# A change to a kernel

A Trainium2 kernel in Tile for eight cores. Each change is traced through the code before it is run; then its result is given, and at the end why.

## The inputs

From the reference program:

~~~python
D_MODEL = 1024
BATCH = 1
SEQ = 512
DEPTH = 2
D_FF = 4 * D_MODEL
EPS = 1e-6
NEG_BIG = -1e30
M_HEADS = 4
M_DIM = D_MODEL // 16
M_WIDTH = M_HEADS * M_DIM
M_CONV = 4
M_CHUNK = 128
A_HEADS = 4
A_DIM = D_MODEL // 16
A_WIDTH = A_HEADS * 2 * A_DIM
ROT_DIM = A_DIM // 4
ROPE_THETA = 500000.0
Q_BLOCK = 128
H_HEADS = 4
H_DK = D_MODEL // 16
H_DV = D_MODEL // 16
H_WIDTH = H_HEADS * H_DV
H_CHUNK = 64
D_MIX = M_WIDTH + A_WIDTH + H_WIDTH
M_COLS = 4 * M_WIDTH + 2 * M_HEADS
A_COLS = 3 * A_WIDTH
H_COLS = 4 * H_WIDTH
D_IN = M_COLS + A_COLS + H_COLS
kernel_name = 'hymba_style_mlstm_diffattn_hgrn2'
_drawn_inputs = setup_float32
def setup_float32(seed: int = 0) -> dict:
    key = jax.random.key(0)
    ks = jax.random.split(key, 20)
    f32 = jnp.float32
    nrm = lambda k, shp, s: jax.random.normal(k, shp, f32) * s
    f_bias = jnp.broadcast_to(jnp.linspace(3.0, 6.0, M_HEADS, dtype=f32), (DEPTH, M_HEADS))
    mlstm_gate_b = jnp.stack([nrm(ks[4], (DEPTH, M_HEADS), 0.1), f_bias + nrm(ks[5], (DEPTH, M_HEADS), 0.1)], axis=1)
    return {
        'x': jax.random.normal(ks[0], (BATCH, SEQ, D_MODEL), f32),
        'norm1_g': 1.0 + nrm(ks[1], (DEPTH, D_MODEL), 0.02),
        'w_in': nrm(ks[2], (DEPTH, D_MODEL, D_IN), D_MODEL ** -0.5),
        'mlstm_conv_w': nrm(ks[3], (DEPTH, M_CONV, 2 * M_WIDTH), M_CONV ** -0.5),
        'mlstm_gate_b': mlstm_gate_b,
        'mlstm_norm_g': 1.0 + nrm(ks[6], (DEPTH, M_DIM), 0.02),
        'diff_q_norm_g': 1.0 + nrm(ks[7], (DEPTH, A_DIM), 0.02),
        'diff_k_norm_g': 1.0 + nrm(ks[8], (DEPTH, A_DIM), 0.02),
        'diff_lambda': nrm(ks[9], (DEPTH, 4, A_DIM), 0.1),
        'diff_subln_g': 1.0 + nrm(ks[10], (DEPTH, 2 * A_DIM), 0.02),
        'hgrn_lb_param': nrm(ks[11], (DEPTH, H_HEADS * H_DK), 1.0),
        'hgrn_norm_g': 1.0 + nrm(ks[12], (DEPTH, H_DV), 0.02),
        'w_out': nrm(ks[13], (DEPTH, D_MIX, D_MODEL), D_MIX ** -0.5),
        'norm2_g': 1.0 + nrm(ks[14], (DEPTH, D_MODEL), 0.02),
        'w_up': nrm(ks[15], (DEPTH, D_MODEL, D_FF), D_MODEL ** -0.5),
        'w_down': nrm(ks[16], (DEPTH, D_FF, D_MODEL), D_FF ** -0.5),
    }
def setup_float32(seed=0):
    import zlib
    import numpy as np
    out = dict(_drawn_inputs(seed))
    spreads = {}
    factors = {'mlstm_norm_g': 8.0,
     'diff_q_norm_g': 4.968,
     'diff_k_norm_g': 4.705,
     'diff_subln_g': 4.471,
     'hgrn_lb_param': 3.101,
     'hgrn_norm_g': 8.0}
    for name, (base, spread) in spreads.items():
        noise = np.random.default_rng([zlib.crc32(name.encode()), seed]).standard_normal(out[name].shape)
        drawn = base * np.exp(spread * noise) if base else spread * noise
        out[name] = __import__('jax').numpy.asarray(drawn.astype(out[name].dtype))
    for name, factor in factors.items():
        out[name] = (out[name] * factor).astype(out[name].dtype)
    return out
def setup_inputs():
    return {k: jnp.asarray(v).astype(jnp.bfloat16) for k, v in setup_float32(0).items()}
~~~

## The kernel

This version passes the check below. Parts that the changes do not touch are left out, as marked.

~~~python
import math
import ml_dtypes
import numpy as np
import concourse.bass as bass
import concourse.tile as tile
from concourse import mybir
AF = mybir.ActivationFunctionType
ALU = mybir.AluOpType
AX = mybir.AxisListType
BF = mybir.dt.bfloat16
F32 = mybir.dt.float32
G8 = [list(range(8))]
T = 512
EPS = 1e-6
DBG = None
LEVELS = [64, 32, 16, 8, 4, 2, 1]
def input_shard_spec():
    c8 = ("core_a", "core_b", "hbm")
    return {
        "w_out": (None, None, c8),
        "w_up": (None, None, c8),
        "w_down": (None, c8, None),
    }
def _consts():
# ... lines 25 to 69 left out
    c["F"] = np.concatenate([np.eye(128), inc], axis=1).astype(np.float32)
    return c
def kernel(tc, ins, outs):
    nc = tc.nc
    C = _consts()
    pid = nc.partition_id()
    h4 = pid % 4
    def dump(name, ap):
        if DBG is not None:
            shp = list(ap.shape)
            d = nc.dram_tensor("dbg_" + name, shp, ap.dtype)
            DBG.append(("dbg_" + name, shp))
            nc.sync.dma_start(out=d[:] if len(shp) == 2 else d[:, :, :], in_=ap)
    with tc.tile_pool(name="sb", bufs=1) as sb, tc.tile_pool(name="wk", bufs=2) as wk, tc.tile_pool(
        name="ps", bufs=8, space=bass.MemoryType.PSUM
    ) as ps, tc.manual_schedule(engines={mybir.EngineType.PE, mybir.EngineType.SP}):
        nc.scalar.preload_act_table_set("natural_log_exp_and_others")
        def pt(name):
            return ps.tile([128, 512], F32, name=name, tag="b")
        def ptb(name):
            return ps.tile([128, 1024], BF, name=name, tag="b")
        V, S, PE, POOL = nc.vector, nc.scalar, nc.tensor, nc.gpsimd
        def warm(n, p):
            for _ in range(n):
                PE.matmul(p[:], cid[:], filler[:], start=True, stop=True)
        x_ap = ins["x"]
        xin = sb.tile([128, 4, 1024], BF, name="xin", tag="part")
        xo = sb.tile([128, 4, 128], BF, name="xo")
        cid = sb.tile([128, 128], BF, name="cid")
        spg = sb.tile([8, 128], BF, name="spg")
        spo = sb.tile([4, 128], BF, name="spo")
# ... lines 101 to 104 left out
        sp = sb.tile([16, 128], BF, name="sp")
        nc.vector.memset(sp[:], 0.0)
        rowp = sb.tile([1, 768], BF, name="rowp")
        nc.gpsimd.memset(rowp[:], 0.0)
        win = [sb.tile([128, 8, 514], BF, name=f"win{l}") for l in range(2)]
        wo = [sb.tile([128, 8, 128], BF, name=f"wo{l}") for l in range(2)]
        wu = [sb.tile([128, 8, 512], BF, name=f"wu{l}") for l in range(2)]
        wd = [sb.tile([128, 4, 1024], BF, name=f"wd{l}") for l in range(2)]
        cA = sb.tile([128, 384], BF, name="cA")
        cB = sb.tile([128, 17 * 128], BF, name="cB")
        cT = cB[:, 0:2048].bitcast(F32)
        trif = sb.tile([128, 128], F32, name="trif")
        cT_d = nc.inline_tensor(C["T"], name="c_T")
        cA_d = nc.inline_tensor(C["A"], name="c_A")
        cB_d = nc.inline_tensor(C["B"], name="c_B")
        cF_d = nc.inline_tensor(C["F"], name="c_F")
        def load_win(l):
            w = ins["w_in"][l].rearrange("(k p) c -> p k c", p=128)
            def piece(dst, base, stride, n):
                nc.sync.dma_start(out=win[l][:, :, dst : dst + n], in_=w[:, :, bass.ds(h4 * stride + base, n)])
            return piece
        def load_win_a(l):
            piece = load_win(l)
            for j in (1, 0, 2):
                piece(128 * j, 1032 + 512 * j, 128, 128)
        def load_win_b(l):
            piece = load_win(l)
            for dst, base in (
                (0, 0), (64, 256), (192, 2824), (256, 768), (320, 3336), (386, 512), (450, 3080),
            ):
                piece(dst, base, 64, 64)
            piece(384, 1024, 1, 1)
            piece(385, 1028, 1, 1)
            piece(128, 2568, 64, 64)
        def load_rest(l):
            woap = ins["w_out"][l]
            nc.sync.dma_start(out=wo[l][:, 0:4, :], in_=woap[256:768, :].rearrange("(s p) c -> p s c", p=128))
            nc.sync.dma_start(out=wo[l][0:64, 4:8, :], in_=woap[0:256, :].rearrange("(s p) c -> p s c", p=64))
            nc.sync.dma_start(out=wo[l][64:128, 4:8, :], in_=woap[768:1024, :].rearrange("(s p) c -> p s c", p=64))
            nc.sync.dma_start(out=wu[l][:], in_=ins["w_up"][l].rearrange("(k p) c -> p k c", p=128))
            nc.sync.dma_start(out=wd[l][:], in_=ins["w_down"][l].rearrange("(k p) c -> p k c", p=128))
# ... lines 146 to 186 left out
        ones = sb.tile([128, 128], BF, name="ones")
        V.memset(ones[:], 1.0)
        filler = sb.tile([128, 512], BF, name="filler")
        POOL.memset(filler[:], 1.0)
        onesf = sb.tile([128, 128], F32, name="onesf")
        V.memset(onesf[:], 1.0)
        epst = sb.tile([128, 1], F32, name="epst")
        V.memset(epst[:], EPS)
        nrow = sb.tile([1, 512], F32, name="nrow")
        POOL.memset(nrow[:], -1e30)
        scol = sb.tile([128, 1], F32, name="scol")
        V.memset(scol[0:64, :], 1.0)
        V.memset(scol[64:128, :], 0.125)
        zr = sb.tile([128, 4], F32, name="zr")
# ... lines 201 to 203 left out
        gcol = sb.tile([128, 12], F32, name="gcol")
        V.tensor_copy(gcol[:, 0:8], p[:, 0:8])
        identf = sb.tile([128, 128], F32, name="identf")
        V.tensor_copy(identf[:], cid[:])
        sst = sb.tile([128, 4], F32, name="sst0")
        def first_stats(bs):
            for b in bs:
                xsq = wk.tile([128, 1024], BF, name="xsq", tag="xsq", bufs=1)
                S.activation(xsq[:], xin[:, b, :], AF.Square, accum_out=sst[:, b : b + 1])
        def x_tiles(nm, extra=(2, 2)):
            return [
                sb.tile([128, 8, 128 + extra[h]], F32, name=f"x{nm}h{h}", tag=f"xall{h}", bufs=2) for h in range(2)
            ]
        def xtok(xa, k, b):
            return bf(xa[b // 2])[:, k, 128 * (b % 2) : 128 * (b % 2) + 128]
        def bf(t):
            return t[:].bitcast(BF)
        xall = x_tiles("0")
        xres = sb.tile([128, 512], F32, name="xres0")
        def first_res():
            p = ptb("xot")
            for b in range(4):
                PE.transpose(p[:, b * 128 : (b + 1) * 128], xo[:, b, :], cid[:])
            PE.transpose(p[:, 512:516], spo[:], cid[0:4, 0:4])
            V.tensor_copy(xres[:], p[:, 0:512])
            V.tensor_copy(gcol[:, 8:12], p[:, 512:516])
        def first_x(xlo=None):
            first_stats((0, 1))
            for k in range(8):
# ... lines 233 to 236 left out
                for h in range(2):
                    ph = p[:, 256 * h : 256 * h + 256]
                    xh = bf(xall[h])[:, k, 0:256]
                    if xlo is not None or k % 4 == 3:
                        S.activation(xh, ph, AF.Copy, scale=g)
                    else:
                        V.tensor_scalar(xh, ph, g, None, op0=ALU.mult)
                    if xlo is not None:
                        V.scalar_tensor_tensor(xlo[h][:, k, :], ph, g, xh, op0=ALU.mult, op1=ALU.subtract)
                if xlo is None and k == 3:
                    first_stats((2,))
            first_stats((2, 3) if xlo is not None else (3,))
        pc = sb.tile([128, 16], F32, name="pc")
        rb = sb.tile([128, 768], F32, name="rb")
        nlam = sb.tile([128, 2], F32, name="nlam")
        dg = sb.tile([128, 2, 4, 128], BF, name="dg")
        def small_cols():
            p = ptb("spt")
            PE.transpose(p[:, 0:16], sp[:], cid[0:16, 0:16])
            V.tensor_copy(pc[:], p[:, 0:16])
        def small_rows(n):
            for a in range(0, n, 512):
                m = min(512, n - a)
                p = pt("rbp")
                PE.matmul(p[:, 0:m], ones[0:1, :], rowp[:, a : a + m], start=True, stop=True)
                S.copy(rb[:, a : a + m], p[:, 0:m])
        def params_a():
# ... lines 264 to 266 left out
            lp = sb.tile([128, 4, 64], F32, name="lp")
            rl = rb[:, 0:512].rearrange("p (a two d) -> p a two d", two=2, d=64)
            POOL.tensor_tensor(lp[:], rl[:, :, 0, :], rl[:, :, 1, :], op=ALU.mult)
            ls = sb.tile([128, 4], F32, name="ls")
# ... lines 271 to 279 left out
        def lower_bound(p0, p1, shape, nm):
            mx = sb.tile(shape, F32, name=nm + "mx")
            e = [sb.tile(shape, F32, name=f"{nm}e{i}") for i in range(2)]
# ... lines 283 to 289 left out
            lb = sb.tile(shape, F32, name=nm + "lb")
            V.tensor_tensor(lb[:], e[1][:], mx[:], op=ALU.mult)
            return lb, e[0], mx
        def rstd_act(out, in_, scale, eps=True):
            if eps:
                S.activation(out, in_, AF.Ln, scale=scale, bias=epst[0 : in_.shape[0], :])
            else:
                S.activation(out, in_, AF.Ln, scale=scale)
            S.activation(out, out, AF.Exp, scale=-0.5)
        def rstd_into(r, ss, power, hs=slice(0, 4)):
            S.activation(r[:, hs], ss[:, hs], AF.Ln, scale=1.0 / 1024, bias=epst[:])
            S.activation(r[:, hs], r[:, hs], AF.Exp, scale=power)
        def token_rstd(ss, nm, power):
            r = sb.tile([128, 4], F32, name="tr" + nm, tag="tr")
            rstd_into(r, ss, power)
            return r
        def diag4(cols, nm):
            d = sb.tile([128, 4, 128], F32, name="d4" + nm, tag="d4")
            V.tensor_tensor(
                d[:], identf[:].unsqueeze(1).to_broadcast([128, 4, 128]),
                cols[:].unsqueeze(2).to_broadcast([128, 4, 128]), op=ALU.mult,
            )
            return d[:].rearrange("p b t -> p (b t)")
        def rank_sum(xh, ss, h):
            n = xh.shape[2] - 128
            V.tensor_reduce(
                ss[:, 2 * h + 2 - n : 2 * h + 2], xh[:, :, 128:].rearrange("p r b -> p b r"), axis=AX.X, op=ALU.add
            )
        def project(p, w, c0, xa, h, extra=None):
            hs = slice(256 * h, 256 * h + 256)
            for k in range(8):
                PE.matmul(p[:, hs], w[:, k, c0 : c0 + 128], bf(xa[h])[:, k, 0:256], start=k == 0, stop=extra is None and k == 7)
                if extra is not None:
                    PE.matmul(p[:, hs], w[:, k, c0 : c0 + 128], extra[h][:, k, :], start=False, stop=k == 7)
        def project_tok(w, xa, b):
            p = pt("ptok")
            for k in range(8):
                PE.matmul(p[:, 0:322], xtok(xa, k, b), w[:, k, 192:514], start=k == 0, stop=k == 7)
            return p
        def row_cast(p, cols, b0, n):
            r = wk.tile([128, 8], BF, name="rhl", tag="rhl")
            V.tensor_copy(r[:, 0:n], cols[:, b0 : b0 + n])
            V.tensor_tensor(r[:, 4 : 4 + n], cols[:, b0 : b0 + n], r[:, 0:n], op=ALU.subtract)
            for i in range(2):
                d = wk.tile([128, n, 128], BF, name="rd", tag=f"rd{i}")
                V.tensor_tensor(
                    d[:], cid[:].unsqueeze(1).to_broadcast([128, n, 128]),
                    r[:, 4 * i : 4 * i + n].unsqueeze(2).to_broadcast([128, n, 128]), op=ALU.mult,
                )
                PE.matmul(p, ones[:], d[:].rearrange("p b t -> p (b t)"), start=i == 0, stop=i == 1)
        def row_tile(nm):
            return sb.tile([128, 512], F32, name="rs" + nm, tag="rs")
        def row_rstd(rc, rs, h):
            p = pt("prs")
            row_cast(p[:, 0:256], rc, 2 * h, 2)
            S.copy(rs[:, 256 * h : 256 * h + 256], p[:, 0:256])
        def out_t(tok, mixT, h):
            p = ptb("mt")
            for j in range(2):
                PE.transpose(p[:, j * 128 : (j + 1) * 128], tok[:, 2 * h + j, :], cid[:])
            V.tensor_copy(mixT[:, 256 * h : 256 * h + 256], p[:, 0:256])
        def mixer_a(l, xa, sst, tok, mixT, sfx, pre=None):
            w = win[l]
            xlo = None
            if l == 0:
                xlo = [sb.tile([128, 8, 256], BF, name=f"xlo{h}", tag=f"gath{h}") for h in range(2)]
# ... lines 356 to 359 left out
            e4 = sb.tile([128, 4], F32, name="e4" + sfx, tag="Ae4")
            ed = sb.tile([128, 4, 128], F32, name="ed" + sfx, tag="d4")
            us = [wk.tile([128, 512], F32, name="qu", tag="f0", bufs=2) for j in range(2)]
            sqs = [wk.tile([128, 512], BF, name="qsq", tag="qsq", bufs=2) for j in range(2)]
            t1s = [wk.tile([128, 512], F32, name="t1", tag="f1", bufs=2) for j in range(2)]
            t2s = [wk.tile([128, 512], F32, name="t2", tag="f2", bufs=2) for j in range(2)]
            rk = wk.tile([128, 512], F32, name="qr", tag="f3", bufs=1)
            qf = sb.tile([128, 512], F32, name="qf" + sfx, tag="Aqf")
            kf = sb.tile([128, 512], F32, name="kf" + sfx, tag="Akf")
            qs = sb.tile([128, 4, 2], F32, name="qs" + sfx, tag="Aqs")
            v = sb.tile([128, 4, 128], BF, name="v" + sfx, tag="Av")
            pgs = []
            def gains():
                for j in range(2):
                    pgs.append(wk.tile([128, 128], F32, name="pg", tag="pg", bufs=2))
                    POOL.tensor_scalar(pgs[j][:], perm, g0[j], None, op0=ALU.mult)
            def norm_eps(b0, b1):
                bs, n = slice(b0, b1), b1 - b0
                V.tensor_scalar(e4[:, bs], sst[:, bs], EPS / 1024, EPS * EPS, op0=ALU.mult, op1=ALU.add)
                V.tensor_tensor(
                    ed[:, bs, :], identf[:].unsqueeze(1).to_broadcast([128, n, 128]),
                    e4[:, bs].unsqueeze(2).to_broadcast([128, n, 128]), op=ALU.mult,
                )
            def copies(b0, b1, pk, pq):
                ts = slice(128 * b0, 128 * b1)
                for j, p_ in ((1, pk), (0, pq)):
                    S.copy(us[j][:, ts], p_[:, ts])
                    S.activation(sqs[j][:, ts], us[j][:, ts], AF.Square)
            def rope(b0, b1):
                bs, ts, n = slice(b0, b1), slice(128 * b0, 128 * b1), b1 - b0
                if n == 4:
                    mk, mq, rots = pt("mk")[:], pt("mq"), [pt("rot0")[:], pt("rot1")[:]]
                else:
                    mq, rot = pt("mq"), pt("rot")
                    mk, mq, rots = mq[:, 0:256], mq[:, 256:264], [rot[:, 0:256], rot[:, 256:512]]
                PE.matmul(mk, onesf[:], ed[:, bs, :].rearrange("p b t -> p (b t)"), start=True, stop=False)
                PE.matmul(rots[1], pgs[1][:], us[1][:, ts], start=True, stop=True)
                PE.matmul(mk, bo, sqs[1][:, ts], start=False, stop=True)
                rstd_act(rk[:, ts], mk, 1.0, eps=False)
                PE.matmul(rots[0], pgs[0][:], us[0][:, ts], start=True, stop=True)
                for b in range(b0, b1):
                    PE.matmul(mq[:, 2 * (b - b0) : 2 * (b - b0) + 2], sqs[0][:, b * 128 : (b + 1) * 128], bo[:, 0:128:64], start=True, stop=True)
                V.tensor_tensor(
                    qs[:, bs, :], mq[:, 0 : 2 * n].rearrange("p (b c) -> p b c", c=2),
                    e4[:, bs].unsqueeze(2).to_broadcast([128, n, 2]), op=ALU.add,
                )
                rstd_act(qs[:, bs, :], qs[:, bs, :], 1.0, eps=False)
                for j in (1, 0):
                    t1, t2 = t1s[j], t2s[j]
                    V.scalar_tensor_tensor(t1[:, ts], us[j][:, ts], g0[j], cosT[:, ts], op0=ALU.mult, op1=ALU.mult)
                    V.tensor_tensor(t2[:, ts], rots[j], sinT[:, ts], op=ALU.mult)
                    V.tensor_tensor((qf, t1)[j][:, ts], t1[:, ts], t2[:, ts], op=ALU.add)
                    if j == 1:
                        V.tensor_tensor(kf[:, ts], t1[:, ts], rk[:, ts], op=ALU.mult)
            def project_v(b0, b1, pv):
                for b in range(b0, b1):
                    for k in range(8):
                        PE.matmul(
                            pv[:, b * 128 : (b + 1) * 128], xtok(xa, k, b), w[:, k, 256:384],
                            start=k == 0, stop=k == 7,
                        )
                for b in range(b0, b1):
                    S.activation(v[:, b, :], pv[:, b * 128 : (b + 1) * 128], AF.Copy, scale=rc[:, b : b + 1])
            low = []
            def scores(i, idle=0):
                n = (i + 1) * 128
                e = [wk.tile([128, 512 if i > 1 else 256], BF, name="e", tag=f"e{i // 2}", bufs=4) for c in range(2)]
                mx = wk.tile([128, 2], F32, name="mx", tag="mx", bufs=4)
                sm = wk.tile([128, 2], F32, name="sm", tag="sm", bufs=4)
                if i < 2:
                    if not low:
                        low.extend(pt("psc") for c in range(2))
                    s = [p[:, 128 * i : 128 * i + n] for p in low]
                else:
                    s = [pt("psc")[:, 0:n] for c in range(2)]
                for c in range(2):
                    warm(idle * (1 - c), low[0] if i < 2 else None)
                    cb = 64 * c
                    PE.matmul(s[c], qf[cb : cb + 64, i * 128 : n], kf[cb : cb + 64, 0:n], start=True, stop=False)
                    PE.matmul(s[c][:, i * 128 : n], cid[:], neg, start=False, stop=True)
                    V.tensor_reduce(mx[:, c : c + 1], s[c], axis=AX.X, op=ALU.max, negate=True)
                    V.tensor_tensor(mx[:, c : c + 1], mx[:, c : c + 1], qs[:, i, c : c + 1], op=ALU.mult)
                for c in range(2):
                    S.activation(
                        e[c][:, 0:n], s[c], AF.Exp, bias=mx[:, c : c + 1], scale=qs[:, i, c : c + 1], accum_out=sm[:, c : c + 1]
                    )
                return e, sm
            def weights(i, sm):
                V.reciprocal(sm[:], sm[:])
                dgs = wk.tile([128, 2, 128], BF, name="dgr", tag="dgr", bufs=3)
                V.tensor_scalar(dgs[:, 0, :], cid[:], sm[:, 0:1], None, op0=ALU.mult)
                V.tensor_scalar(dgs[:, 1, :], cid[:], sm[:, 1:2], nlam[:, l : l + 1], op0=ALU.mult, op1=ALU.mult)
                return dgs
            def values(i, es, sm, idle=0):
                n = (i + 1) * 128
# ... lines 455 to 461 left out
                at = wk.tile([128, 512], BF, name="at", tag="at")
                if i % 2 == 0:
                    S.copy(at[:, 0:n], ap_[:, 0:n])
                else:
                    V.tensor_copy(at[:, 0:n], ap_[:, 0:n])
                o = pt("po")
                for j in range(i + 1):
                    PE.matmul(o[:, 0:128], at[:, j * 128 : (j + 1) * 128], v[:, j, :], start=j == 0, stop=j == i)
                osq = wk.tile([128, 128], F32, name="osq", tag="f4")
                ss = wk.tile([128, 1], F32, name="ss", tag="ss")
                S.activation(osq[:], o[:, 0:128], AF.Square, accum_out=ss[:])
                rstd_act(ss[:], ss[:], 1.0 / 128)
                V.scalar_tensor_tensor(
                    tok[:, i, :], o[:, 0:128], ss[:], rb[:, 512 + 128 * l : 640 + 128 * l], op0=ALU.mult, op1=ALU.mult
                )
            if l == 0:
# ... lines 478 to 480 left out
                        project(p_, w, c0, xa, h, xlo)
                first_res()
                rc = sb.tile([128, 4], F32, name="rc0a", tag="rc")
                rstd_into(rc, sst, -0.5)
                norm_eps(0, 4)
                params_a()
                gains()
                copies(0, 4, pk, pq)
                rope(0, 4)
                project_v(0, 4, pt("pv"))
                sc1 = scores(1, 4)
                sc0 = scores(0)
            else:
                (pq, pk), rc, rs_in = pre
                gains()
                norm_eps(0, 2)
                copies(0, 2, pk, pq)
                rope(0, 2)
                pv = pt("pv")
                project_v(0, 2, pv)
                rs_in()
                rank_sum(xa[1], sst, 1)
                rstd_into(rc, sst, -0.5, slice(2, 4))
                norm_eps(2, 4)
                project(pk, w, 128, xa, 1)
                project(pq, w, 0, xa, 1)
                copies(2, 4, pk, pq)
                sc1 = scores(1)
                rope(2, 4)
                sc0 = scores(0)
                project_v(2, 4, pv)
            sc3 = scores(3)
            sc2 = scores(2)
            values(1, *sc1)
            values(0, *sc0)
            out_t(tok, mixT, 0)
            values(3, *sc3)
            values(2, *sc2)
        def mixer_b(l, xa, sst, tok, mixT, sfx, pre=None):
            w = win[l]
            cmask2 = cB[:, 1536:1920].rearrange("p (a t) -> p a t", a=12)
            negm = cB[:, 2048:2176]
            def st(shape, dt, nm, **kw):
                return sb.tile(shape, dt, name=nm + sfx, tag="B" + nm, **kw)
            G = st([128, 4, 130], F32, "G")
            L3 = st([128, 4, 64], F32, "L3")
            vh = st([128, 4, 2, 65], BF, "vh")
            gi = st([128, 4, 2], F32, "gi")
            AT = st([128, 2, 2, 128], BF, "AT")
            nrc = st([128, 4], F32, "nrc")
            ub = st([128, 516], BF, "ub")
            POOL.memset(vh[:, :, :, 64:65], 1.0)
            POOL.memset(ub[:, 0:3], 0.0)
            def tok_post(b, p):
                rcb = rc[:, b : b + 1]
                V.tensor_scalar(nrc[:, b : b + 1], rcb, -1.0, None, op0=ALU.mult)
                S.activation(L3[:, b, :], p[:, 0:64], AF.Exp, scale=nrc[:, b : b + 1])
                S.activation(G[:, b, :], p[:, 64:194], AF.Copy, scale=rcb)
            def tok_rest(b, p):
                S.activation(
                    vh[:, b, :, 0:64], p[:, 194:322].rearrange("p (a d) -> p a d", a=2), AF.Copy, scale=rc[:, b : b + 1]
                )
# ... lines 543 to 546 left out
            def forget(b0, b1):
                bs, n = slice(b0, b1), b1 - b0
                e = L3[:, bs, :]
                bh = lambda t: t[:].rearrange("p j h d -> p h j d")[:, b0 // 2 : b1 // 2]
                hj = lambda t: t.rearrange("p (h j) d -> p h j d", j=2)
                V.tensor_scalar(e, e, 1e17, None, op0=ALU.min)
                if l == 0:
                    S.activation(ld[:, bs, :], e, AF.Ln, bias=1.0)
                    V.tensor_scalar(bh(lh), hj(ld[:, bs, :]), -1.0, None, op0=ALU.mult)
                    for h in range(b0 // 2, b1 // 2):
                        V.scalar_tensor_tensor(
                            ll[:, :, h, :], ld[:, 2 * h : 2 * h + 2, :], -1.0, lh[:, :, h, :], op0=ALU.mult, op1=ALU.subtract
                        )
                else:
                    V.tensor_tensor(l2[:, bs, :], e, lbr[0][:].unsqueeze(1).to_broadcast([128, n, 64]), op=ALU.mult)
                    S.activation(e, e, AF.Ln, bias=1.0)
# ... lines 563 to 575 left out
            def gates(b0, b1):
                bs, n = slice(b0, b1), b1 - b0
                V.tensor_tensor(gi[:, bs, :], G[:, bs, 128:130], gb.unsqueeze(1).to_broadcast([128, n, 2]), op=ALU.add)
                fx = gi[:, bs, 1]
                V.scalar_tensor_tensor(ax[:, bs], fx, -1.0, fx, op0=ALU.mult, op1=ALU.max)
                S.activation(ax[:, bs], ax[:, bs], AF.Exp, scale=-1.0)
                S.activation(ax[:, bs], ax[:, bs], AF.Ln, bias=1.0)
                V.scalar_tensor_tensor(lfm[:, bs], fx, 0.0, ax[:, bs], op0=ALU.min, op1=ALU.subtract)
                c0 = max(b0, 1)
                V.tensor_tensor_scan(
                    lfc[:, c0:b1], lfm[:, c0 - 1 : b1 - 1], zr[:, c0:b1], lfc[:, c0 - 1 : c0], op0=ALU.add, op1=ALU.add
                )
            def gate_sum(b0, b1):
                bs = slice(b0, b1)
                pF = pt("pF")
                PE.matmul(pF[:, bs], trif[:], lfm[:, bs], start=True, stop=False)
                PE.matmul(pF[:, bs], onesf[:], lfc[:, bs], start=False, stop=True)
                V.tensor_copy(Fc[:, bs], pF[:, bs])
                V.tensor_tensor(gc[:, bs], gi[:, bs, 0], Fc[:, bs], op=ALU.subtract)
                V.tensor_scalar(gk[:, bs], gc[:, bs], -math.log(32.0), None, op0=ALU.add)
            def gate_max(b0, b1):
                pr = pt("pr")
                for b in range(b0, b1):
                    PE.transpose(pr[0:1, 128 * b : 128 * b + 128], gc[:, b : b + 1], identf[:])
                ts = slice(128 * b0, 128 * b1)
                V.tensor_tensor_scan(
                    mrow[:, ts], pr[0:1, ts], nrow[:, ts], 0.0 if b0 == 0 else mrow[:, 128 * b0 - 1 : 128 * b0], op0=ALU.max, op1=ALU.max
                )
            xqf = wk.tile([128, 2, 256], F32, name="xqf", tag="f2", bufs=2)
            def hgrn_in(h):
                ts = slice(256 * h, 256 * h + 256)
                for a in range(2):
                    ps_ = slice(64 * a, 64 * a + 64)
                    V.tensor_tensor(xqf[64 * h : 64 * h + 64, a, :], pqf[ps_, ts], rs[ps_, ts], op=ALU.mult)
            def conv_in(h):
                V.tensor_tensor(
                    ub[:, 3 + 256 * h : 259 + 256 * h], pm[:, 256 * h : 256 * h + 256], rs[:, 256 * h : 256 * h + 256], op=ALU.mult
                )
            def conv(h):
                for j in range(4):
                    PE.matmul(
                        pcv[:, 256 * h : 256 * h + 256], dg[:, l, j, :], ub[:, j + 256 * h : j + 256 * h + 256], start=j == 0, stop=j == 3
                    )
            sgo = st([128, 4, 64], F32, "sgo")
            sgg = st([128, 4, 64], F32, "sgg")
            def out_gates():
                th = st([128, 4, 128], F32, "th")
                S.activation(th[:], G[:, :, 0:128], AF.Tanh, scale=0.5)
                V.scalar_tensor_tensor(
                    sgo[:], th[:, :, 0:64], 1.0, rb[:, 64 * l : 64 * l + 64].unsqueeze(1).to_broadcast([128, 4, 64]), op0=ALU.add, op1=ALU.mult
                )
                V.scalar_tensor_tensor(sgg[:], th[:, :, 64:128], 1.0, xg[:], op0=ALU.add, op1=ALU.mult)
            if l == 0:
# ... lines 629 to 632 left out
                rc = sb.tile([128, 4], F32, name="rc0b", tag="rc")
                rstd_into(rc, sst, -0.5)
                rs = row_tile("0")
                for h in range(2):
# ... lines 637 to 659 left out
                first_res()
            else:
                (pm, pqf), rc, x_in = pre
                rs = row_tile("1")
                row_rstd(rc, rs, 0)
                ptoks = [project_tok(w, xa, b) for b in range(2)]
                x_in()
                conv_in(0)
                hgrn_in(0)
                tok_post(0, ptoks[0])
                tok_rest(0, ptoks[0])
                tok_post(1, ptoks[1])
                rank_sum(xa[1], sst, 1)
                rstd_into(rc, sst, -0.5, slice(2, 4))
                tok_rest(1, ptoks[1])
                forget(0, 2)
# ... lines 676 to 700 left out
            tc_ = wk.tile([128, 512], F32, name="tc", tag="f1", bufs=2)
# ... lines 702 to 705 left out
                hgrn_in(0)
            hgrn_in(1)
            tq = wk.tile([128, 2, 256], F32, name="tq", tag="f2", bufs=2)
            S.activation(tq[:], xqf[:], AF.Tanh, scale=0.5)
            q2 = st([128, 256], BF, "q2")
            k2 = st([128, 256], BF, "k2")
            V.scalar_tensor_tensor(kb[:], tc_[64:128, :], 1.0, pcv[64:128, :], op0=ALU.add, op1=ALU.mult)
            V.scalar_tensor_tensor(qk[:], tc_[0:64, :], 1.0, pcv[0:64, :], op0=ALU.add, op1=ALU.mult)
            V.scalar_tensor_tensor(q2[:], tq[:, 0, :], 1.0, xqf[:, 0, :], op0=ALU.add, op1=ALU.mult)
            if l == 0:
                V.tensor_scalar(k2[:], tq[:, 1, :], -0.25, 0.25, op0=ALU.mult, op1=ALU.add)
            else:
                V.tensor_scalar(k2[:], tq[:, 1, :], omc[1], omc[0], op0=ALU.mult, op1=ALU.add)
            E = st([128, 2, 8, 128], BF, "E")
            EC = st([128, 256], BF, "EC")
            def decay(j):
                ea, eb = pt("ea"), pt("eb")
                cols_b = 512 if j == 0 else 1024
                for dst, co in ((ea, 0), (eb, cols_b)):
                    for t_ in (lh, ll):
                        PE.matmul(
                            dst[:], t_[:, j, :, :].rearrange("p h d -> p (h d)"), cB[:, co : co + 512], start=t_ is lh, stop=t_ is ll
                        )
                S.activation(E[:, j, 0:4, :], ea[:].rearrange("p (a t) -> p a t", a=4), AF.Exp)
                S.activation(E[:, j, 4:8, :], eb[:].rearrange("p (a t) -> p a t", a=4), AF.Exp)
            W = []
            def weight(j):
                w_ = sb.tile([128, (4 - j) * 128], F32, name=f"W{j}" + sfx, tag=("rs2", "act", "BW2", "BW3")[j])
                S.activation(w_[:], spot[j], AF.Exp, scale=-1.0, bias=gk[:, j : j + 1])
                W.append(w_)
            Ps = []
            def scores(j):
                n = (4 - j) * 128
                s = pt("pS")
                PE.matmul(s[:, 0:n], kb[:, 128 * j : 128 * j + 128], qk[:, 128 * j :], start=True, stop=True)
                P = st([128, 512], BF, f"P{j}")
                V.tensor_tensor(P[:, 0:n], s[:, 0:n], W[j][:], op=ALU.mult)
                Ps.append(P)
            decay(0)
            ec = pt("ec")
            SUF, INC = cB[:, 896:1024], cB[:, 1408:1536]
            for h, j, mats in (
                (0, 0, ((0, SUF), (1, ones[:]))),
                (0, 1, ((1, SUF),)),
                (1, 0, ((2, INC),)),
                (1, 1, ((3, INC), (2, ones[:]))),
            ):
                hs = slice(64 * h, 64 * h + 64)
                terms = [(t_, c, m) for c, m in mats for t_ in (lh, ll)]
                for n, (t_, c, m) in enumerate(terms):
                    PE.matmul(
                        ec[hs, j * 128 : j * 128 + 128], t_[:, c % 2, c // 2, :], m, start=n == 0, stop=n == len(terms) - 1
                    )
            S.activation(EC[:], ec[:, 0:256], AF.Exp)
            gate_max(0 if l == 0 else 2, 4)
            decay(1)
            out_gates()
            pM = [pt(f"pM{i}") for i in range(3)]
            spot = [pM[0][:, 0:512], pM[1][:, 0:384], pM[2][:, 0:256], pM[1][:, 384:512]]
            for j in range(4):
                PE.matmul(spot[j], ones[0:1, :], mrow[:, 128 * j :], start=True, stop=False)
                PE.matmul(spot[j][:, 0:128], cid[:], negm, start=False, stop=True)
            pmc = pt("pmc")
            for b in range(4):
                PE.matmul(pmc[:, b : b + 1], mrow[:, 128 * b : 128 * b + 128], ones[0:1, 0:1], start=True, stop=True)
            enm = st([128, 4], F32, "enm")
            V.tensor_tensor(enm[:], pmc[:, 0:4], Fc[:], op=ALU.add)
# ... lines 773 to 778 left out
            X = st([128, 2, 8, 128], BF, "X")
            qv = q2[:].rearrange("p (j t) -> p j t", j=2)
            kv = k2[:].rearrange("p (j t) -> p j t", j=2)
            for li, m in enumerate(LEVELS):
                eng = POOL if m in (16, 2) else V
                for side, src in ((0, kv), (1, qv)):
                    sl = lambda a: a.rearrange("p j (b s m) -> p j b s m", s=2, m=m)[:, :, :, side, :]
                    eng.tensor_tensor(sl(X[:, :, li, :]), sl(E[:, :, li, :]), sl(src), op=ALU.mult)
            V.tensor_tensor(X[:, 0, 7, :], E[:, 0, 7, :], kv[:, 0, :], op=ALU.mult)
            V.tensor_tensor(X[:, 1, 7, :], E[:, 1, 7, :], qv[:, 1, :], op=ALU.mult)
            XC = st([64, 256], BF, "XC")
            XQ = st([64, 256], BF, "XQ")
            V.tensor_tensor(XC[:], EC[0:64, :], k2[0:64, :], op=ALU.mult)
            V.tensor_tensor(XQ[:], EC[64:128, :], q2[64:128, :], op=ALU.mult)
            def intra(h):
# ... lines 794 to 797 left out
                for j in range(2):
                    PE.matmul(pav[0:64, j, 64:128], X[hs, j, 0, 0:64], X[hs, j, 0, 64:128], start=True, stop=True)
                    for b in (0, 64):
                        PE.matmul(
                            pav[b : b + 32, j, b + 32 : b + 64], X[hs, j, 1, b : b + 32], X[hs, j, 1, b + 32 : b + 64],
                            start=True, stop=True,
                        )
                    for li in range(6):
                        for b in range(0, 128, 32):
                            bs = slice(b, b + 32)
                            if li < 5:
                                a_, b_ = X[hs, j, 2 + li, bs], X[hs, j, 2 + li, bs]
                            else:
                                a_, b_ = kv[hs, j, bs], qv[hs, j, bs]
                            PE.matmul(pdv[bs, j, li, :], a_, b_, start=True, stop=True)
                md = wk.tile([128, 2, 6, 32], BF, name="md", tag="f5", bufs=2)
                V.tensor_tensor(
# ... lines 815 to 817 left out
                cd = wk.tile([128, 2, 32], F32, name="cd", tag="f6", bufs=2)
                V.tensor_reduce(cd[:], md[:].rearrange("p j a t -> p j t a"), axis=AX.X, op=ALU.add)
                for a in range(4):
                    bs = slice(32 * a, 32 * a + 32)
                    (POOL if a % 2 else V).tensor_copy(AT[bs, h, :, bs], cd[bs, :, :])
                S.copy(AT[0:64, h, :, 64:128], pav[0:64, :, 64:128])
                S.copy(AT[0:32, h, :, 32:64], pav[0:32, :, 32:64])
                S.copy(AT[64:96, h, :, 96:128], pav[64:96, :, 96:128])
            OB = st([128, 6, 128], BF, "OB")
            def inter(h):
                hs = slice(64 * h, 64 * h + 64)
                pb = pt("pB")
                PE.matmul(pb[:, 0:128], X[hs, 0, 7, :], X[hs, 1, 7, :], start=True, stop=True)
                S.copy(OB[:, h, :], pb[:, 0:128])
            def cross():
                pb2 = pt("pB2")
                for s in range(2):
                    PE.matmul(pb2[:, 256 * s : 256 * s + 256], XC[:, 128 * s : 128 * s + 128], XQ[:], start=True, stop=True)
                S.copy(OB[:, 2:6, :], pb2[:].rearrange("p (a t) -> p a t", a=4))
            off = {1: [(0, 0)], 2: [(2, 0), (4, 1)], 3: [(1, 2), (3, 0), (5, 1)]}
            def output(h):
# ... lines 839 to 849 left out
                for j in range(2):
                    b = 2 * h + j
                    V.scalar_tensor_tensor(
                        tok[:, b, 64:128], ho[:, 64 * j : 64 * j + 64], ss[:, 1, b : b + 1], sgg[:, b, :], op0=ALU.mult, op1=ALU.mult
                    )
            mo = pt("mo")
# ... lines 856 to 859 left out
            osq = sb.tile([128, 2, 4, 64], F32, name="osq" + sfx, tag="d4")
# ... lines 861 to 871 left out
            cross()
            hm = st([128, 4, 64], F32, "hm")
            rstd_act(ss[:, 0, :], ss[:, 0, :], 1.0 / 64, eps=False)
            for b in range(4):
                S.activation(hm[:, b, :], mv[:, b, 0:64], AF.Copy, scale=ss[:, 0, b : b + 1])
            for h in range(2):
                bs = slice(2 * h, 2 * h + 2)
                POOL.tensor_tensor(tok[:, bs, 0:64], hm[:, bs, :], sgo[:, bs, :], op=ALU.mult)
            intra(1)
            output(0)
            out_t(tok, mixT, 0)
            output(1)
        def gather(cc, sem, dst, src):
            return cc.remote_dma_broadcast_einops(dst[:], src, remote_sem=sem, repeat="R p f -> S p R f")
        def squares(p, xr, b0):
            sq = wk.tile([128, 256], BF, name="sq", tag="sq")
            S.activation(sq[:], xr, AF.Square)
            for b in range(2):
                PE.matmul(p[:, b0 + b : b0 + b + 1], sq[:, b * 128 : (b + 1) * 128], ones[:, 0:1], start=True, stop=True)
        def send_x(cc, sem, xr, gain, dst, nm, h):
            xb = sb.tile([128, 130], F32, name=f"xb{nm}{h}", tag=f"xb{h}")
            p = pt("pss")
            squares(p, xr, 0)
            V.tensor_scalar(bf(xb)[:, 0:256], xr, gain, None, op0=ALU.mult)
            V.tensor_copy(xb[:, 128:130], p[:, 0:2])
            return gather(cc, sem, dst, xb[:])
        lbr, omc = [], []
        pre = None
        for l in range(2):
            mixT = sb.tile([128, 512], BF, name=f"mixT{l}", tag="mixT")
            xg2 = sb.tile([128, 512], F32, name=f"xg2{l}", tag="part")
            tok = sb.tile([128, 4, 128], BF, name=f"tok{l}", tag="tok")
            def arm_a():
                mixer_a(l, xall, sst, tok, mixT, f"A{l}", pre)
                if l == 0:
                    load_win_a(1)
            def arm_b():
                with tc.manual_schedule(
                    engines={mybir.EngineType.PE, mybir.EngineType.SP, mybir.EngineType.Activation}
                ):
                    mixer_b(l, xall, sst, tok, mixT, f"B{l}", pre)
                if l == 0:
                    load_win_b(1)
                    lbr.append(lower_bound(rb[:, 256:320], rb[:, 320:384], [128, 64], "lbr")[0])
                    _, e_, r_ = lower_bound(pc[:, 8:9], pc[:, 9:10], [128, 1], "lbc")
                    om = sb.tile([128, 2], F32, name="om")
                    for i, c in ((0, 0.25), (1, -0.25)):
                        V.scalar_tensor_tensor(om[:, i : i + 1], e_[:], c, r_[:], op0=ALU.mult, op1=ALU.mult)
                        omc.append(om[:, i : i + 1])
            with tc.If(pid >= 4) as cmp:
                arm_b()
            with cmp.Else():
                arm_a()
            if l == 0:
                load_rest(1)
            HS = [slice(0, 256), slice(256, 512)]
            xres2 = sb.tile([128, 512], F32, name=f"xres2{l}", tag="xres2")
            POOL.tensor_scalar(xg2[:], xres[:], gcol[:, 8 + l : 9 + l], None, op0=ALU.mult)
            mixall = [sb.tile([128, 8, 256], BF, name=f"mixall{l}{h}", tag=f"gath{h}") for h in range(2)]
            x2 = x_tiles(f"m{l}", (0, 4))
            ss2 = sb.tile([128, 4], F32, name=f"ss2{l}", tag="ss2")
            act = sb.tile([128, 4, 512], BF, name=f"act{l}", tag="act")
            part = sb.tile([128, 2, 8, 256], BF, name=f"part{l}", tag="part")
            def up(h, between=lambda m: None):
                if h == 1:
                    rank_sum(x2[1], ss2, 1)
                for m in range(4):
                    between(m)
                    p = pt("pup")
                    for k in range(8):
                        PE.matmul(
                            p[:, 0:256], wu[l][:, k, 128 * m : 128 * m + 128], bf(x2[h])[:, k, 0:256], start=k == 0, stop=k == 7
                        )
                    r = wk.tile([128, 256], BF, name="r", tag="r")
                    S.activation(r[:], p[:, 0:256], AF.Relu)
                    V.tensor_tensor(act[:, m, HS[h]], r[:], r[:], op=ALU.mult)
            with tc.collective(replica_groups=G8, shared_outs=[t[:] for t in mixall + x2], sems=4) as cc:
                s_ = cc.sems
                def w_out(h, inc):
                    cc.wait_inc(s_[h], inc, acquire=[mixall[h][:]])
                    p = pt("pwo")
                    for k in range(8):
                        PE.matmul(p[:, 0:256], wo[l][:, k, :], mixall[h][:, k, :], start=k == 0, stop=k == 7)
                    xb = sb.tile([128, 128 + 4 * h], F32, name=f"xb{l}{h}", tag=f"xb{h}")
                    V.scalar_tensor_tensor(
                        bf(xb)[:, 0:256], p[:, 0:256], gcol[:, 8 + l : 9 + l], xg2[:, HS[h]], op0=ALU.mult, op1=ALU.add
                    )
                    V.tensor_tensor(xres2[:, HS[h]], p[:, 0:256], xres[:, HS[h]], op=ALU.add)
                    return xb
                xb0 = w_out(0, gather(cc, s_[0], mixall[0], mixT[:, HS[0]]))
                incx = [gather(cc, s_[2], x2[0], xb0[:])]
                out_t(tok, mixT, 1)
                inc1 = gather(cc, s_[1], mixall[1], mixT[:, HS[1]])
                warm(7, pt("idle"))
                cc.wait_inc(s_[2], incx[0], acquire=[x2[0][:]])
                state = []
                def second_half(m):
                    if m == 1:
                        state.append(w_out(1, inc1))
                    elif m == 2:
                        xb = state[0]
                        p = pt("pss")
                        for h in range(2):
                            squares(p, xres2[:, HS[h]], 2 * h)
                        V.tensor_copy(xb[:, 128:132], p[:, 0:4])
                        incx.append(gather(cc, s_[3], x2[1], xb[:]))
                up(0, second_half)
                cc.wait_inc(s_[3], incx[1], acquire=[x2[1][:]])
            dump(f"x1{l}", xres2[:])
            def down(h, between=None):
                for m in range(8):
# ... lines 983 to 985 left out
                    for k in range(4):
                        PE.matmul(
                            p[:, 0:256], wd[l][:, k, 128 * m : 128 * m + 128], act[:, k, HS[h]], start=k == 0, stop=k == 3
                        )
                    if m % 2 == 0:
                        V.tensor_copy(part[:, h, m, :], p[:, 0:256])
                    else:
                        S.copy(part[:, h, m, :], p[:, 0:256])
            def reduce(h, out):
                p = pt("psum")
                for k in range(8):
                    PE.matmul(p[:, 0:256], cid[:], prt[h][:, k, :], start=k == 0, stop=k == 7)
                y = wk.tile([128, 256], F32, name="y", tag="y")
                V.tensor_tensor(y[:], p[:, 0:256], rs2[:, HS[h]], op=ALU.mult)
                V.tensor_tensor(out, y[:], xres2[:, HS[h]], op=ALU.add)
            prt = [sb.tile([128, 8, 256], BF, name=f"prt{l}{h}", tag=f"gath{h}") for h in range(2)]
            if l == 0:
                xres = sb.tile([128, 512], F32, name=f"xresn{l}", tag="xresn")
                xall = x_tiles(f"n{l}")
                sst = sb.tile([128, 4], F32, name="sst1")
                dsts = xall
            else:
                fin = [
                    bf(t).rearrange("p r f -> p (r f)")[:, 0:2048].rearrange("p (b d) -> p b d", b=2) for t in x_tiles("fin")
                ]
                dsts = fin
            with tc.collective(replica_groups=G8, shared_outs=[t[:] for t in prt] + [t[:] if l == 0 else t for t in dsts], sems=4) as cc:
                s_ = cc.sems
                def exchange(h):
                    return cc.remote_dma_broadcast_einops(prt[h][:], part[:, h, :, :], remote_sem=s_[h], rearrange="R p S f -> S p R f")
                incf = {}
                def finish(h):
                    if l == 0:
                        reduce(h, xres[:, HS[h]])
                        def send():
                            incf[h] = send_x(cc, s_[2 + h], xres[:, HS[h]], gcol[:, 11:12], xall[h], f"c{l}", h)
                        return send
                    xb = sb.tile([128, 256], BF, name=f"xf{h}", tag=f"xb{h}")
                    reduce(h, xb[:])
                    def send():
                        p = ptb("pfin")
                        for b in range(2):
                            PE.transpose(p[:, b * 128 : (b + 1) * 128], xb[:, b * 128 : (b + 1) * 128], cid[:])
                        fo = sb.tile([128, 2, 128], BF, name=f"fo{h}")
                        V.tensor_copy(fo[:], p[:, 0:256].rearrange("p (b d) -> p b d", b=2))
                        incf[h] = cc.remote_dma_broadcast_einops(
                            fin[h], fo[:], remote_sem=s_[2 + h], repeat="R p b d -> S p b (R d)"
                        )
                    return send
                def first_half():
                    rank_sum(xall[0], sst, 0)
                    rc = sb.tile([128, 4], F32, name="rc1", tag="rc")
                    rstd_into(rc, sst, -0.5, slice(0, 2))
                    pf = [pt("pre0"), pt("pre1")]
                    for i in range(2):
                        project(pf[i], win[1], 128 * i, xall, 0)
                    return pf, rc
                down(0)
                inc0 = exchange(0)
                up(1)
                prs = pt("prs2")
                row_cast(prs[:], token_rstd(ss2, f"m{l}", -1.0), 0, 4)
                rs2 = sb.tile([128, 512], F32, name=f"rs2{l}", tag="rs2")
                S.copy(rs2[:], prs[:])
                cc.wait_inc(s_[0], inc0, acquire=[prt[0][:]])
                down(1, finish(0))
                inc1 = exchange(1)
                cc.wait_inc(s_[2], incf[0], acquire=[dsts[0][:] if l == 0 else dsts[0]])
                if l == 0:
                    pre = first_half()
                else:
                    nc.sync.dma_start(out=outs[0][0, 0:256, :].rearrange("(b p) d -> p b d", p=128), in_=fin[0])
                cc.wait_inc(s_[1], inc1, acquire=[prt[1][:]])
                finish(1)()
                def x_in():
                    cc.wait_inc(s_[3], incf[1], acquire=[dsts[1][:] if l == 0 else dsts[1]])
                if l == 0:
                    pre = (*pre, x_in)
                else:
                    x_in()
            if l == 0:
                dump(f"x2{l}", xres[:])
            else:
                nc.sync.dma_start(out=outs[0][0, 256:512, :].rearrange("(b p) d -> p b d", p=128), in_=fin[1])
~~~

## The check

Each version is built for the chip and then run in the instruction-level simulator with its race detector on. The run must end, and the outputs must be finite and agree with the reference within bounds. A version can fail by a data race, a semaphore race, a deadlock, NaN or inf, wrong values, a read of memory that it has not written, or a refusal by the build. The simulator fills memory that was never written with NaN and refuses most reads of bytes that still belong to an earlier tile. Tile gives a tile its slot at its first write; tiles of one tag take their slots in the order in which the code first writes them, while other ready work may be reordered; a deadlock over slots is found when the kernel is built.

## Change 1, to the kernel above

~~~diff
--- before.py
+++ after.py
@@ -505,8 +505,8 @@
                 project(pk, w, 128, xa, 1)
                 project(pq, w, 0, xa, 1)
                 copies(2, 4, pk, pq)
+                rope(2, 4)
                 sc1 = scores(1)
-                rope(2, 4)
                 sc0 = scores(0)
                 project_v(2, 4, pv)
             sc3 = scores(3)
@@ -896,16 +896,16 @@
             V.tensor_copy(xb[:, 128:130], p[:, 0:2])
             return gather(cc, sem, dst, xb[:])
         lbr, omc = [], []
-        pre = None
-        for l in range(2):
+        def mixers(l, before=lambda first: None):
+            tok = sb.tile([128, 4, 128], BF, name=f"tok{l}", tag="tok")
             mixT = sb.tile([128, 512], BF, name=f"mixT{l}", tag="mixT")
             xg2 = sb.tile([128, 512], F32, name=f"xg2{l}", tag="part")
-            tok = sb.tile([128, 4, 128], BF, name=f"tok{l}", tag="tok")
             def arm_a():
-                mixer_a(l, xall, sst, tok, mixT, f"A{l}", pre)
+                mixer_a(l, xall, sst, tok, mixT, f"A{l}", before(False))
                 if l == 0:
                     load_win_a(1)
             def arm_b():
+                pre = before(True)
                 with tc.manual_schedule(
                     engines={mybir.EngineType.PE, mybir.EngineType.SP, mybir.EngineType.Activation}
                 ):
@@ -922,7 +922,10 @@
                 arm_b()
             with cmp.Else():
                 arm_a()
+            return tok, mixT, xg2
+        for l in range(2):
             if l == 0:
+                tok, mixT, xg2 = mixers(0)
                 load_rest(1)
             HS = [slice(0, 256), slice(256, 512)]
             xres2 = sb.tile([128, 512], F32, name=f"xres2{l}", tag="xres2")
@@ -1052,17 +1055,19 @@
                 inc1 = exchange(1)
                 cc.wait_inc(s_[2], incf[0], acquire=[dsts[0][:] if l == 0 else dsts[0]])
                 if l == 0:
-                    pre = first_half()
+                    def x_in():
+                        cc.wait_inc(s_[3], incf[1], acquire=[xall[1][:]])
+                    def last_half(first):
+                        cc.wait_inc(s_[1], inc1, acquire=[prt[1][:]])
+                        pre = first_half() if first else None
+                        finish(1)()
+                        return (*(pre or first_half()), x_in)
+                    tok, mixT, xg2 = mixers(1, last_half)
                 else:
                     nc.sync.dma_start(out=outs[0][0, 0:256, :].rearrange("(b p) d -> p b d", p=128), in_=fin[0])
-                cc.wait_inc(s_[1], inc1, acquire=[prt[1][:]])
-                finish(1)()
-                def x_in():
-                    cc.wait_inc(s_[3], incf[1], acquire=[dsts[1][:] if l == 0 else dsts[1]])
-                if l == 0:
-                    pre = (*pre, x_in)
-                else:
-                    x_in()
+                    cc.wait_inc(s_[1], inc1, acquire=[prt[1][:]])
+                    finish(1)()
+                    cc.wait_inc(s_[3], incf[1], acquire=[dsts[1]])
             if l == 0:
                 dump(f"x2{l}", xres[:])
             else:
~~~

### Trace

1. The hunks, in order.
- `mixer_a`, layer 1: `rope(2, 4)` moves ahead of `scores(1)`. Touches PSUM tag "b" (8 slots), `mq`, `rot`, `low`, `kf`, `qf`, `qs`.
- `mixers(l, before)` replaces the head of the loop. `tok`, `mixT` and `xg2` (tags "tok", "mixT", "part") are made inside it, `tok` now first.
- `arm_a` passes `before(False)` to the mixer. `arm_b` runs `pre = before(True)` ahead of its nested `manual_schedule`.
- `mixers` returns the three tiles, and layer 0 calls it at the loop top.
- In layer 0's second collective, `first_half()`, the `s_[1]` wait and `finish(1)()` move into `last_half`, called once per arm of `tc.If(pid >= 4)`. `x_in` acquires `xall[1][:]`. Layer 1 keeps the straight sequence.

2. Names. In `mixers(0)` the default `before` returns None, so `pre` is None, and `l == 0` branches do not unpack it. In `mixers(1, last_half)`, `last_half` returns `(*pre, x_in)` or `(*first_half(), x_in)`, which is `(pf, rc, x_in)`. This matches `(pm, pqf), rc, x_in = pre` and `(pq, pk), rc, rs_in = pre`. `finish` and `send` read the outer `l`, still 0 while `mixers(1)` is traced, because `mixers` has its own parameter `l`. `finish(1)` therefore takes the `xres` branch, with gain `gcol[:, 11:12]`. Closed by the binding rules.

3. Does the rope swap starve PSUM or change a value? `copies(2, 4, pk, pq)` has filled `us` and `sqs` columns 256:512 before `rope(2, 4)` starts. `scores(1)` reads `qf[.., 128:256]`, `kf[.., 0:256]` and `qs[:, 1, ..]`, all written by `rope(0, 2)`; the swap gives it nothing unwritten. Banks in order: `pre0`, `pre1`, `mq`, `rot`, `pv`, then the second `mq`, `rot`: seven at most even if none were freed. Then `low` takes two, and the first `mq`/`rot` readers precede it. No later instruction is needed to free them. Closed.

4. Semaphores of the moved waits. `exchange(1)` is issued before the If on every core, so `s_[1]` receives its increments without either arm having run. Each core runs exactly one arm, hence one `cc.wait_inc(s_[1], inc1, ...)`, one `gather` on `s_[3]` and one `x_in`. Is `incf[1]` mixed between arms? Arm B traces `finish(1)()`, then its mixer calls `x_in()`, reading the value just stored. Arm A then overwrites it and uses its own. The two gathers have the same shape, so the same amount. All eight cores send before they wait on `s_[3]`: `finish(1)()` precedes the return from `last_half`, and `x_in` comes later in both mixers. No cross-core cycle follows. `x_in` already ran once per arm in the earlier order, so a wait in both arms is not new in form.

5. Buffers written in the arms. `sst1` has columns 0:2 written by `first_half` and 2:4 by `rank_sum(xa[1], sst, 1)`, before `rstd_into` reads each part. `norm_eps(0, 2)` reads only 0:2. `xres[:, 256:512]` is written by `reduce` in each arm, and later `xg2` and `xres2` read it after the If. `rc1` is made in each arm with tag "rc"; arm B's copy has its last reader in arm B. `xb` with tag "xb1" is likewise separate per arm. `xall[1]` is read only after `x_in`. No unwritten bytes are found.

6. Removing the two banks held across both arms: `pf` formerly had readers in both arms and so lived through the whole If. Now each arm allocates its own pair. PSUM pressure falls.

7. Which tiles made before the If are now read in both arms? `finish(1)` calls `reduce(1, ...)`, whose lines are `PE.matmul(p[:, 0:256], cid[:], prt[h][:, k, :], ...)`, `V.tensor_tensor(y[:], p[:, 0:256], rs2[:, HS[h]], op=ALU.mult)` and the add of `xres2[:, HS[h]]`. So `prt01` (tag "gath1"), `rs20` (tag "rs2") and `xres20` (tag "xres2") each have an accessor in arm B and another in arm A. Formerly all three had their last accessor before the If.

8. Does any line inside an arm need those slots? "gath1" in a mixer is `xlo`, only at `l == 0`; the next user is `mixall`, after the If. "xres2" is next taken by `xres21`, after the If. "rs2" is different. `weight(j)` in `mixer_b` makes `W0` with `tag=("rs2", "act", "BW2", "BW3")[j]`. Pool `sb` has `bufs=1`, and `rs2` is made by `sb.tile([128, 512], F32, name=f"rs2{l}", tag="rs2")`. One slot serves `rs20` and `W0`.

9. Running that slot by hand. Layer 0: arm B writes `W0B0`; after the If, `rs20` takes the slot by `S.copy(rs2[:], prs[:])`. `finish(0)` reads columns 0:256. The If opens: arm B's `finish(1)()` reads columns 256:512; then `mixer_b` reaches `S.activation(w_[:], spot[0], AF.Exp, ...)`, the first write of `W0B1`, which needs the only "rs2" slot. `rs20` still has an accessor: the `V.tensor_tensor` in arm A, traced later under `cmp.Else()`. A tile's release depends on all its accessors, so it follows arm A. Arm A is the Else, scheduled as a unit after the If block. Arm B cannot finish without `W0B1`, and `W0B1` cannot get a slot until arm A's reader is placed.

10. Could reordering dissolve it? An If block is one discrete unit, and instructions inside do not interleave with those outside; the Else must directly follow. So arm A's read cannot be placed ahead of `W0B1`. Could liveness be judged per arm? At run time a core in arm B never executes arm A's read, so the chip has no conflict; only the slot allocator's bookkeeping makes the cycle. The printed lines do not show branch-wise releases.

11. The other shared tags in `mixer_b`: `W1` takes "act", and `act0`'s last reader is `down(1, ...)`, before the If. `osq` takes "d4", whose `ed` tiles belong to arm A, traced after. `rs` takes "rs", used only by `mixer_b`. The wk tags "f1" and "f2" have tiles confined to one arm. Only "rs2" crosses.

12. Engine legality: the new arm lines are ones the kernel already used. `reduce` reads one PSUM operand on VectorE, within the Trainium skill's limit of one PSUM tensor input per VectorE instruction in its PSUM page. `send_x` keeps PSUM away from GpSimd.

13. Weighing. Names, semaphores, values and PSUM hold up. The one structural fault is the single "rs2" slot: `rs20` is read in both arms while `W0B1` wants the slot inside the first. By the release rule this is a slot cycle at build, ahead of any simulation. The remaining doubt is whether the scheduler frees a tile per branch. Forecast: a deadlock over slots in the build.

Verdict before the run: it deadlocks (chance of passing: 35 in 100).

### Result

The version deadlocked.

~~~text
concourse.bass_interp.DeadlockException: Deadlock detected!
Tile W0B1_1873 (needed by I-1874, InstActivation from kernel.py::734) is waiting for a slot of tag 'rs2' of pool 'sb' (bufs=1); all of that tag's slots are held by rs20_1498.
If the tiles on a line above must be live at the same time, raise bufs= for their tag or give some of them another tag.
Core 0, ins I-1878, InstTensorTensor from kernel.py::742 deadlocked waiting for instruction I-1874, InstActivation from kernel.py::734 to complete in instruction I-1878
Core 0, ins I-1880, InstActivation from kernel.py::734 deadlocked waiting for instruction I-1874, InstActivation from kernel.py::734 to start in instruction I-1880
Core 0, ins I-1884, InstTensorTensor from kernel.py::742 deadlocked waiting for instruction I-1880, InstActivation from kernel.py::734 to complete in instruction I-1884
Core 0, ins I-1886, InstActivation from kernel.py::734 deadlocked waiting for instruction I-1880, InstActivation from kernel.py::734 to start in instruction I-1886
Core 0, ins I-1897, InstActivation from kernel.py::777 deadlocked waiting for instruction I-1892, InstActivation from kernel.py::734 to start in instruction I-1897
Core 0, ins I-1898, InstLoadActFuncSet from kernel.py:
~~~

## Trying a fix

Steps 8 and 9 found it: `rs20_1498` holds the one "rs2" slot until arm A's copy of `reduce(1, ...)`, while `W0B1_1873`, written by I-1874 at line 734, asks for it in arm B. `W0` needs a slot free by then; "Aqf" is equal in size.

~~~diff
--- before.py
+++ after.py
@@ -731,5 +731,5 @@
             W = []
             def weight(j):
-                w_ = sb.tile([128, (4 - j) * 128], F32, name=f"W{j}" + sfx, tag=("rs2", "act", "BW2", "BW3")[j])
+                w_ = sb.tile([128, (4 - j) * 128], F32, name=f"W{j}" + sfx, tag=("Aqf", "act", "BW2", "BW3")[j])
                 S.activation(w_[:], spot[j], AF.Exp, scale=-1.0, bias=gk[:, j : j + 1])
                 W.append(w_)
~~~

Every printed access to `qf` lies in arm A and every access to `W0` in arm B, so neither tile of "Aqf" outlives its arm. Both are [128, 512] in F32: no byte is added. Tag "d4" is already shared by both arms. "rs2" then serves only `rs20` and `rs21`. The risk is a second fault hidden by the build's stop, above all in the sends and waits that now stand inside the arms; a pass is likelier than not. Chance of passing: 74 in 100.

The patched version passed the check.

The pass confirms that moving `W0` out of "rs2" ends the slot cycle. It does not show how the patched version behaves on a chip, where it was not run. The patch cures the fault: each tile of "Aqf" has its printed accesses inside one arm. No bytes are added, and no part of the change is given up. Giving `rs20` a tag of its own would add 2 KiB per partition, more than the pools leave free.

## Why change 1 failed

The rule that decides is Tile's: a tile's slot is released only after all its accessors, those traced under `cmp.Else()` included, and a tile written before an If and used inside it keeps its slot until the If ends. Before the change, `finish(1)()` was traced ahead of the If, so every reader of `rs20` preceded `W0B1` and the shared tag was harmless.

On a chip. The build stops while the instructions are being ordered, so no program exists and nothing reaches a chip.

The trace in hindsight. The forecast was right, and step 9 decided it. The message settles step 10's doubt about a release per arm: the slot stays held.

Step 6 holds: each arm's own `pf` pair can be released once that arm's mixer has read it, where the one earlier pair had readers in both arms. Step 3's count of seven starts at `pre0` and leaves out `psum` and `pss`, which `finish(1)()` writes first in `arm_a`. The readers of both are traced before `first_half()`, so its conclusion stands.

Step 11 holds as well. Tiles of the tags "rc" and "xb1" are made anew in each arm, so none of them has a reader in both, and the patched version passed with only the tag of `W0` changed.

Steps 3 and 4 met no run in the failing version, because the build stopped first. The patched version keeps the same `rope` order and the same moved waits, and it passed.

To carry over. When an access to an earlier tile is moved into an arm of an If, or into both arms, list the tags of the tiles it touches and check whether either arm needs more slots of such a tag than those tiles leave free. With `bufs=1` the first write of any other tile of the tag there is already too many.
